# A change to a kernel

A Trainium2 kernel in raw Bass. Each change is traced through the code before it is run; then its result is given, and at the end why.

## The inputs

From the reference program:

~~~python
D_MODEL = 2048
BATCH = 1
SEQ = 256
DEPTH = 1
D_MIX = D_MODEL
D_POOL = D_MIX // 2
POOL_WINDOWS = (2, 4, 8, 16)
N_POOL_GROUPS = len(POOL_WINDOWS)
POOL_GROUP = D_POOL // N_POOL_GROUPS
D_ATTN = D_MIX - D_POOL
HEAD_DIM = 128
N_HEADS = D_ATTN // HEAD_DIM
IDX_HEADS = 16
IDX_DIM = 64
TOPK_MAX = 256
Q_BLOCK = 128
D_FF = 5632
CONV_WIDTH = 3
EPS = 1e-6
D_IN = D_POOL + 3 * D_ATTN + IDX_HEADS * IDX_DIM + IDX_DIM + IDX_HEADS
D_MIX_2 = D_MODEL
CONV_W = D_MIX_2 // 2
CONV_GROUPS = 16
GLA_HEADS = 4
GLA_DV = D_MIX_2 - CONV_W
HEAD_V = GLA_DV // GLA_HEADS
GLA_DK = GLA_DV // 2
HEAD_K = GLA_DK // GLA_HEADS
GATE_RANK = 16
GATE_TAU = 16
CHUNK = 64
CONV_K = 3
D_IN_2 = 3 * CONV_W + 2 * GLA_DK + 2 * GLA_DV + GATE_RANK
_drawn_inputs = setup_inputs
def setup_inputs(seed=0):
    out = dict(first_inputs(seed))
    for name, value in second_inputs(seed + 1).items():
        if name != "x":
            out[name + "_2"] = value
    return out
def setup_inputs(seed=0):
    import zlib
    import numpy as np
    out = dict(_drawn_inputs(seed))
    spreads = {}
    factors = {'pool_scale': 4.679,
     'q_norm_g': 8.0,
     'k_norm_g': 8.0,
     'ffn_norm_g': 4.056,
     'conv_b': 8.0,
     'b_mod_2': 4.57,
     'mix_pre_w_2': 13.27,
     'mix_post_w_2': 40.816,
     'gate_w2_2': 2.964,
     'gate_b_2': 200.0,
     'gla_norm_w_2': 200.0,
     'ffn_pre_w_2': 20.405,
     'ffn_post_w_2': 42.136}
    for name, (base, spread) in spreads.items():
        noise = np.random.default_rng([zlib.crc32(name.encode()), seed]).standard_normal(out[name].shape)
        drawn = base * np.exp(spread * noise) if base else spread * noise
        out[name] = jnp.asarray(drawn.astype(out[name].dtype))
    for name, factor in factors.items():
        out[name] = (out[name] * factor).astype(out[name].dtype)
    return out
~~~

## The kernel

This version passes the check below. Parts that the changes do not touch are left out, as marked.

~~~python
from contextlib import ExitStack
import numpy as np
import concourse.bass as bass
from concourse import mybir
F32 = mybir.dt.float32
F32R = mybir.dt.float32r
ALU = mybir.AluOpType
ACT = mybir.ActivationFunctionType
AX_X = mybir.AxisListType.X
P = 128
D = 2048
S = 256
TT = S // P
KT = D // P
# ... lines 15 to 19 left out
HD = 128
# ... lines 21 to 25 left out
GLA_DV = 256
# ... lines 27 to 31 left out
BLOCK = 512
KC = 4
CHUNK_EL = KC * BLOCK
HALF = CHUNK_EL // 2
RAW_SLOTS = 4
HL_SLOTS = 4
# ... lines 38 to 46 left out
A_ATTN, A_FFN, A_PSC, A_MPRE, A_FPRE, A_MPOST, A_GB, A_QG, A_KG, A_GLA, A_CW = 0, 16, 32, 40, 56, 72, 88, 92, 93, 94, 96
# ... lines 48 to 50 left out
XT_PIECES = ((0, 1), (1, 2), (2, 4), (4, 6), (6, 8), (8, 12), (12, 16))
XT_STARTS = {a: i for i, (a, b) in enumerate(XT_PIECES)}
# ... lines 53 to 120 left out
def two_blocks(nc, consts, x_in, xT_in, cols_in, rests, out, w):
    with ExitStack() as ctx:
# ... lines 123 to 125 left out
        def sem(name):
            if name not in sems:
                sems[name] = ctx.enter_context(nc.semaphore(name))
            return sems[name]
        raw = sb("raw", [P, RAW_SLOTS, CHUNK_EL])
        w_hi = sb("w_hi", [P, HL_SLOTS, HALF], F32R)
        w_lo = sb("w_lo", [P, HL_SLOTS, HALF], F32R)
# ... lines 133 to 168 left out
        def sm(at, n=1):
# ... lines 170 to 183 left out
        xt = reg(4096, 4096).rearrange("p (k s) -> p k s", k=KT)
        gain_first = reg(4096 - KT, KT)
# ... lines 186 to 228 left out
        a_raw = region_r[:, 10240:18432].rearrange("p (k l s) -> p k l s", k=KT, l=2)
# ... lines 230 to 241 left out
        raw_full = [sem(f"raw_full{s}") for s in range(RAW_SLOTS)]
        hi_ready = sem("hi_ready")
        lo_ready = sem("lo_ready")
# ... lines 245 to 247 left out
        act_hi = sem("act_hi")
        act_ready = sem("act_ready")
# ... lines 250 to 259 left out
        FILL = {"in1": 0, "out1": 2, "up1": 3, "in2": 5, "out2": 6, "up2": 7}
# ... lines 261 to 280 left out
        BEFORE_DOWN = {"down1": PH["up1"].pairs[-1], "down2": PH["up2"].pairs[-1]}
# ... lines 282 to 285 left out
        def _(sp):
            def slot_free(n, r=0, stride=16):
# ... lines 288 to 290 left out
                if kind == "g":
                    sp.wait_ge(lo_ready, 2 * (at + 1) + r * stride)
                else:
                    sp.wait_ge(mod_step, at + 1 + r * UNIT_OPS)
            def settled(value):
                return value if type(value) is int else sp.snap(value)
            def load_columns(n, src):
# ... lines 298 to 307 stand in the diff
                             src.rearrange("(k p) n -> p k n", p=P)).then_inc(raw_full[n % RAW_SLOTS], 16)
                if n == 2:
                    load_xT(6)
                if n == 3:
                    sp.dma_start(con[:, 0:C_LVL], consts[:, 0:C_LVL]).then_inc(sem("con_first"), 16)
            def load_xT(i):
                a, b = XT_PIECES[i]
                sp.dma_start(xt[:, a:b, :].rearrange("p k s -> p (k s)"), xT_in[:, KT + S * a:KT + S * b]).then_inc(sem(f"xt_loaded{i}"), 16)
            def load_x():
                sp.wait_ge(sem("sum_spread"), 1)
                for t in range(TT):
                    sp.dma_start(x[:, t, :], x_in[t * P:(t + 1) * P, :]).then_inc(sem("x_loaded"), 16)
            def load_mod(n, c, unit, r):
                src = w["w_mod_2"][bass.ds(settled(unit * BLOCK + c * P + r * BLOCK), P), :]
                slot_free(n, r)
                sp.dma_start(raw[:, n % RAW_SLOTS, :], src).then_inc(raw_full[n % RAW_SLOTS], 16)
            def pairs(name, wt, column, step=0, beside=None):
                ph = PH[name]
                def body(i0, i, r, layout):
                    pair = ph.pairs[i0]
                    for n, kind, at in pair_items(pair):
                        if kind == "g":
                            blk, c = divmod(at - pair.m0, 4)
                            k0 = K_ORDER[name][c] * KC * P
                            src = wt[k0:k0 + KC * P, bass.ds(settled(column(i0, blk) + step * r), BLOCK)]
                            slot_free(n, r)
                            if layout == "S":
                                k0, n0 = c % 2 * 2 * KC * P, column(i0, blk) + S * (c // 2)
                                sp.dma_start(raw[:, n % RAW_SLOTS, :].rearrange("p (k n) -> p k n", k=2 * KC),
                                             wt[k0:k0 + 2 * KC * P, n0:n0 + S].rearrange("(k p) n -> p k n", p=P)).then_inc(
                                                 raw_full[n % RAW_SLOTS], 16)
                                continue
                            load_columns(n, src)
# ... lines 341 to 344 left out
                run_pairs(sp, name, body)
            def down(name, wt):
                ph = PH[name]
                def load(n, kt, r):
                    src = wt[bass.ds(settled(kt * P), P), :]
                    slot_free(n, r)
                    sp.dma_start(raw[:, n % RAW_SLOTS, :], src).then_inc(raw_full[n % RAW_SLOTS], 16)
                for j in range(4):
                    load(ph.n0 + j, j, 0)
                with sp.Fori(0, (FT - 4) // DOWN_BODY) as r:
# ... lines 355 to 359 left out
            def load_rest(name):
                sp.dma_start(REST[name], rests[name]).then_inc(sem(f"rest_{name}"), 16)
            def load_parameters():
                load_rest("in1")
                sp.dma_start(col.rearrange("p n r -> p (n r)"), cols_in).then_inc(sem("cols_loaded"), 16)
                sp.dma_start(con[:, C_LVL:C_N], consts[:, C_LVL:C_N]).then_inc(sem("con_rest"), 16)
                sp.dma_start(c_row[:], w["c_2"].rearrange("(o d) -> o d", o=1).partition_broadcast(P)).then_inc(sem("c_loaded"), 16)
            def load_pool():
                sp.wait_ge(w_used, 2 * (PH["in1"].rest + 1))
                sp.dma_start(pool_w, w["pool_w"].rearrange("g (c p) d -> p g c d", p=P)).then_inc(sem("pool_w_loaded"), 16)
            pairs("in1", w["w_in"], lambda i, blk: IN1_STARTS[i] + BLOCK * blk, beside={RAW_SLOTS + 1: load_parameters, PH["in1"].pairs[2].n0 + 4: load_x, PH["in1"].pairs[2].n0 + 7: load_pool})
            pairs("out1", w["w_out"], lambda i, blk: 1024 * i + BLOCK * blk)
            pairs("up1", w["w_up"], lambda i, blk: BLOCK * i + F * blk, BLOCK)
            sp.wait_ge(sem("pv_done"), 4)
            sp.dma_start(gate_w2, w["gate_w2_2"]).then_inc(sem("gate_loaded"), 16)
# ... lines 375 to 380 left out
            for t in range(TT):
                for n in range(4):
                    cols = slice(BLOCK * n, BLOCK * (n + 1))
                    sp.wait_ge(sem("x_out"), 4 * t + n + 1)
                    sp.dma_start(out[t * P:(t + 1) * P, cols], x[:, t, cols]).then_inc(sem("stored"), 16)
            sp.wait_ge(sem("stored"), 16 * 4 * TT)
        @block.scalar
        def _(act):
            seq = [0]
            def link(ins):
                seq[0] += 1
                ins.then_inc(sem("act_step"), 1)
# ... lines 393 to 401 stand in the diff
                nc.scalar.activation(w_hi[:, hh % HL_SLOTS, :], raw[:, n % RAW_SLOTS, half * HALF:(half + 1) * HALF], ACT.Copy).then_inc(hi_ready, 1)
            def rest_rounds(name, cols):
                act.wait_ge(sem(f"rest_{name}"), 16)
                n_el = KT * cols // 2
                for half in range(2):
                    hh = 2 * PH[name].rest + half
                    act.wait_ge(w_used, hh - HL_SLOTS + 1)
                    nc.scalar.activation(w_hi[:, hh % HL_SLOTS, 0:n_el], REST[name][:, half * n_el:(half + 1) * n_el],
                                         ACT.Copy).then_inc(hi_ready, 1)
            def lead(name, halves=range(4)):
                for h in halves:
                    round_half(PH[name].m0 + h // 2, h % 2)
            def pairs(name, epi, narrow=0, between=None):
                ph = PH[name]
                def body(i0, i, r, layout):
                    pair = ph.pairs[i0]
                    for c in range(8):
# ... lines 419 to 423 left out
                        elif c == 1 and i0 > 0:
# ... lines 425 to 427 left out
                        elif c == 5:
# ... lines 429 to 434 left out
            def low_out_halved(name, i0, blk, sub):
# ... lines 436 to 440 left out
                nc.scalar.activation(low_half_block(name, sub), main(sub).rearrange("p (f l s) -> p f l s", f=2, l=2)[:, :, 1, :],
                                     ACT.Copy).then_inc(sem("halved_low"), 1)
# ... lines 443 to 445 left out
            flat = xt.rearrange("p k s -> p (k s)")
            def square(src, at, total):
                n = src.shape[-1]
                return nc.scalar.activation(flat[:, at:at + n], src, ACT.Square, scale=D ** -0.5, accum_out=sm(total))
# ... lines 450 to 455 left out
            def root_of_last(done, last, rest, dst):
                act.wait_ge(sem(done), 4)
                return nc.scalar.activation(sm(dst), sm(last), ACT.Sqrt, bias=sm(rest))
# ... lines 459 to 462 left out
                act.wait_ge(sem("post_ss"), n + 1)
                root_of_last(f"{('post', 'end')[n // 2]}_sq{n % 2}", LAST + 8 + n, P_RSTD + n, P_SD + n).then_inc(sem("post_sd"), 1)
            def normed_part(p, c):
                act.wait_ge(sem("rstd_ready"), 2 * p)
                cols = slice(BLOCK * c, BLOCK * (c + 1))
                nc.scalar.activation(hn[:, 1, cols], x[:, 1, cols], ACT.Copy, scale=sm(RSTD + 2 * p + 1)).then_inc(sem("hn_act"), 1)
# ... lines 469 to 500 stand in the diff
                                         ACT.Square).then_inc(sem("x_squared"), 1)
            def deviation_row():
                act.wait_ge(sem("sum_spread"), 1)
                nc.scalar.activation(rstd_row[0], side(3)[:, 0:S], ACT.Sqrt, bias=sm(EPS_AT), scale=1.0 / D).then_inc(sem("sd_row"), 1)
            def fill_up(k, gain):
                act.wait_ge(sem("turned"), k + 1)
                for kk in range(2):
                    kt = 2 * k + kk
                    nc.scalar.activation(xt_up[:, kt, :], side(k % 4)[:, S * kk:S * (kk + 1)], ACT.Copy,
                                         scale=gain[:, kt:kt + 1]).then_inc(sem("xt_up"), 1)
                act.wait_ge(sem("xt_up"), 2 * k + 2)
                nc.scalar.activation(a_raw_up[:, 2 * k:2 * k + 2, 0, :], xt_up[:, 2 * k:2 * k + 2, :], ACT.Copy).then_inc(act_hi, 1)
            def rstd_to_row():
                act.wait_ge(sem("rstd_spread"), 1)
                nc.scalar.activation(rstd_row[1], side(0)[:, 0:S], ACT.Copy).then_inc(sem("rstd_out"), 1)
            def scaled_hi(n, src, k):
                act.wait_ge(sem("xt_scaled"), 8 * n + k + 1)
                nc.scalar.activation(a_hi[:, 2 * k:2 * k + 2, :], src[:, 2 * k:2 * k + 2, :], ACT.Copy).then_inc(act_hi, 1)
            def norm(p, name, scale, shift=None):
                def evict(k):
                    act.wait_ge(sem("turned"), 8 * (p - 1) + k + 1)
                    for kk in range(2):
                        kt = 2 * k + kk
                        ins = nc.scalar.activation(xt[:, kt, :], turn_bank(p, k)[:, S * kk:S * (kk + 1)], ACT.Identity,
# ... lines 525 to 528 left out
                for k in range(KT // 2):
                    if shift is None:
                        act.wait_ge(sem("turned"), 8 * (p - 1) + k + 1)
                        for kk in range(2):
                            kt = 2 * k + kk
                            ins = nc.scalar.activation(a_hi[:, kt, :], turn_bank(p, k)[:, S * kk:S * (kk + 1)], ACT.Copy,
                                                       scale=scale[:, kt:kt + 1])
                    elif k == 0:
                        for kk in range(2):
                            act.wait_ge(sem("xt_dve"), 5 * (p - 2) + kk + 1)
                            ins = nc.scalar.activation(a_hi[:, kk, :], xt[:, kk, :], ACT.Copy)
# ... lines 540 to 547 left out
                    ins.then_inc(act_hi, 1)
# ... lines 549 to 552 left out
            def split_mixed(src, kts):
                for k in kts:
                    at = 2 * (k % 4)
                    nc.scalar.activation(a_hi[:, 2 * k:2 * k + 2, :], src[:, at:at + 2, :], ACT.Copy).then_inc(act_hi, 1)
            def epi_z(ph, blk, i0, i, r):
# ... lines 558 to 561 left out
                nc.scalar.activation(z[:, bass.ds(2 * i + blk, 1), :].rearrange("p b n -> p (b n)"), main(blk), ACT.Copy).then_inc(epi_done, 1)
            def epi_none(ph, blk, i0, i, r):
                pass
            def low_out(q, ph, blk, i0, i, r):
# ... lines 566 to 569 left out
                nc.scalar.activation(up_low[blk], quad(blk).rearrange("p (f l s) -> p f l s", f=4, l=2)[:, :, 1, :],
                                     ACT.Copy).then_inc(sem("up_low"), 1)
            def last_tap(q, ph, blk, i0, i, r, tiles):
                layer = q + 1
                dst = (c_gate, c_val)[blk]
# ... lines 575 to 587 left out
            def up(name, q, between=None):
                ph = PH[name]
                def body(i0, i, r, layout):
                    pair = ph.pairs[i0]
                    for c in range(8):
                        blk = c // 4
                        ended = (ph, 0, i0, i, r) if blk else (ph, 1, i0 - 1, i - 1, r)
                        for half in range(2):
# ... lines 596 to 598 left out
                            if i0 == 0 and blk == 0:
                                continue
# ... lines 601 to 609 left out
            def down(name, q, up_name):
                ph, ended = PH[name], (PH[up_name], 1, 10, 10, 0)
                def split_g(j, kt):
                    nc.scalar.activation(a_hi[:, j % 4, :], g[:, bass.ds(kt, 1), :].rearrange("p f s -> p (f s)"),
                                         ACT.Copy).then_inc(sem("g_hi"), 1)
# ... lines 615 to 618 left out
                lead(name, range(3))
                low_out(q, *ended)
                lead(name, range(3, 4))
# ... lines 622 to 630 left out
                        act.wait_ge(w_used, 2 * (ph.m0 + j + 1) + 16 * r)
                        split_g(j, r * DOWN_BODY + (4 + j))
                        for half in range(2):
                            round_half(ph.m0 + 4 + j, half, r, 32 if ph.unit is None else 48)
            def load_table(n):
                nc.scalar.activation(sm(SPARE + n - 1), ones[:, 0:1], ACT.Sqrt)
            def conditioning():
# ... lines 638 to 643 stand in the diff
            def rectify(n):
                K = P * (n // 8 + 1)
                act.wait_ge(sem("is_done"), n + 1)
                if n >= 2:
                    act.wait_ge(sem("relu_used"), n - 1)
                nc.scalar.activation(relu_buf[:, n % 2, :, 0:K], side(n % 4).rearrange("p (j s) -> p j s", j=2)[:, :, 0:K],
                                     ACT.Relu).then_inc(sem("relu_ready"), 1)
            def qk_out(n):
                dst, wcol = ((kT, colA(A_KG)), (qT, colA(A_QG)))[n // 4]
                b, t = divmod(n % 4, 2)
                act.wait_ge(sem("qk_turned"), n + 1)
                nc.scalar.activation(dst[:, 4 * b:4 * b + 4, t * P:(t + 1) * P], side(n % 4).rearrange("p (h s) -> p h s", h=4),
                                     ACT.Copy, scale=wcol).then_inc(sem("qkT_ready"), 1)
# ... lines 657 to 661 left out
            def probs_out(u):
                act.wait_ge(sem("p_turned"), u + 1)
                nc.scalar.activation(pT[u], side(u % 3), ACT.Copy).then_inc(sem("pT_ready"), 1)
            def attn_out(n):
                t, hg, b, _ = ATTEND[n]
                act.wait_ge(sem("pv_done"), n + 1)
                nc.scalar.activation(yT_attn[:, 4 * hg:4 * hg + 4, t * P:(t + 1) * P], side(b).rearrange("p (h s) -> p h s", h=4),
                                     ACT.Copy).then_inc(sem("yT_attn_ready"), 1)
            def pool_out(e):
                act.wait_ge(sem("pool_mixed"), e + 1)
                for f in (2 * e, 2 * e + 1):
                    nc.scalar.activation(yT_pool[:, f, :], pool_bank(e)[:, S * (f % 2):S * (f % 2 + 1)], ACT.Copy,
                                         scale=colA(A_PSC + f)).then_inc(sem("yT_pool_ready"), 1)
            def mixer1(at):
# ... lines 676 to 684 left out
                if 7 <= at < 10:
                    for k in SCALED[at - 7]:
                        scaled_hi(0, xt, k)
                if at == 11:
                    nc.scalar.activation(sm(SPARE), ones[:, 0:1], ACT.Sqrt)
                if at == 12:
                    act.wait_ge(sem("widx_turned"), 1)
                    nc.scalar.activation(sm(WIDX, TT * IDX_HEADS), side(2, TT * IDX_HEADS), ACT.Copy).then_inc(sem("widx_ready"), 1)
# ... lines 693 to 754 left out
            act.wait_ge(epi_done, blocks_before("up1"))
# ... lines 756 to 780 left out
            def row_out(q):
                act.wait_ge(sem("gains_ready"), q + 1)
                with nc.allow_non_contiguous_dma(reason="a vector from columns to a row"):
                    act.dma_start(rows[q].rearrange("(k p) -> p k", p=P), sm(GP, KT)).then_inc(sem("row_out"), 16)
# ... lines 785 to 787 left out
            def mixer2(at):
# ... lines 789 to 791 left out
                if at == 8:
                    act.wait_ge(sem("gate_loaded"), 16)
                    act.wait_ge(sem("stack_zero"), 1)
                    for row in (0, 64):
                        nc.scalar.activation(w_stack[row:row + GATE_RANK, :], gate_w2, ACT.Copy).then_inc(sem("gate_hi"), 1)
                if at == 10:
                    act.wait_ge(w_used, 2 * (PH["in2"].rest + 1))
                    for row in (0, 32):
                        nc.scalar.activation(a_stack[row:row + GATE_RANK, :], side(0)[0:GATE_RANK, 0:S], ACT.Copy).then_inc(sem("alrT_hi"), 1)
# ... lines 801 to 819 left out
                if at in (39, 43):
                    b = (at - 39) // 4
                    act.wait_ge(sem("ccx_ready"), b + 1)
                    for f in range(4 * b, 4 * b + 4):
                        nc.scalar.activation(cx[:, f, :], cc[:, f, :], ACT.Copy, scale=colA(A_CW + 16 + f)).then_inc(sem("mix_tap"), 1)
                if at == 39:
                    act.wait_ge(sem("o_done"), 1)
                    nc.scalar.activation(o_gla.rearrange("p t h e -> p (t h e)"), ps[:, SIDE:SIDE + 2048], ACT.Copy).then_inc(sem("o_out"), 1)
# ... lines 828 to 843 left out
            nc.scalar.activation(a_first[:, :, 0, :], yT_gla[:, 0:2, :], ACT.Copy).then_inc(act_hi, 1)
# ... lines 845 to 889 left out
        def _(dve):
# ... lines 891 to 896 left out
            def low_half(m, half, r=0):
                n, hh = RAW_OF[m], 2 * m + half
                dve.wait_ge(hi_ready, hh + 1 + r * 16)
                v.tensor_tensor(w_lo[:, hh % HL_SLOTS, :], raw[:, n % RAW_SLOTS, half * HALF:(half + 1) * HALF],
                                w_hi[:, hh % HL_SLOTS, :].bitcast(F32), ALU.subtract).then_inc(lo_ready, 1)
            def rest_lows(name, cols):
                n_el = KT * cols // 2
                for half in range(2):
                    hh = 2 * PH[name].rest + half
                    dve.wait_ge(hi_ready, hh + 1)
                    v.tensor_tensor(w_lo[:, hh % HL_SLOTS, 0:n_el], REST[name][:, half * n_el:(half + 1) * n_el],
                                    w_hi[:, hh % HL_SLOTS, 0:n_el].bitcast(F32), ALU.subtract).then_inc(lo_ready, 1)
            def lead(name, halves=range(4)):
                for h in halves:
                    low_half(PH[name].m0 + h // 2, h % 2)
            def mod_chunk(k, r):
                n, c = RAW_OF_MOD[k], k % 4
                dve.wait_ge(raw_full[n % RAW_SLOTS], 16 * (n // RAW_SLOTS + 1) + r * 48)
# ... lines 915 to 969 left out
            def norm(p, name, scale, shift=None):
                f = FILL[name]
                def lows(k):
                    if shift is not None and k == 0:
                        dve.wait_ge(sem("shifted_hi"), p - 1)
                        v.tensor_tensor(a_lo[:, 0, :], xt[:, 0, :], a_hi[:, 0, :].bitcast(F32), ALU.subtract).then_inc(sem("shifted_lo"), 1)
                        dve.wait_ge(act_hi, 8 * f + 1)
                        v.tensor_tensor(a_lo[:, 1, :], xt[:, 1, :], a_hi[:, 1, :].bitcast(F32), ALU.subtract).then_inc(act_ready, 1)
                        return
                    dve.wait_ge(act_hi, 8 * f + k + 1)
# ... lines 980 to 990 left out
                    ins.then_inc(act_ready, 1)
# ... lines 992 to 1018 left out
            def split_mixed(name, src, kts, done):
                for n, k in enumerate(kts):
                    at = 2 * (k % 4)
                    dve.wait_ge(act_hi, 8 * FILL[name] + done + n + 1)
                    v.tensor_tensor(a_lo[:, 2 * k:2 * k + 2, :], src[:, at:at + 2, :], a_hi[:, 2 * k:2 * k + 2, :].bitcast(F32),
                                    ALU.subtract).then_inc(act_ready, 1)
# ... lines 1025 to 1046 left out
            def tap(q, ph, blk, i0, i, r, j):
                row = ((4, 5), (7, 8))[q][j]
                shift = 2 - j
                dst = (c_gate, c_val)[blk]
# ... lines 1051 to 1091 left out
            def down(name, q, up_name):
                ph, up_ph = PH[name], PH[up_name]
                def split_g(j, kt, r):
                    dve.wait_ge(sem("g_hi"), FT * q + j + 1 + DOWN_BODY * r)
                    v.tensor_tensor(a_lo[:, j % 4, :], g[:, bass.ds(kt, 1), :].rearrange("p f s -> p (f s)"),
                                    a_hi[:, j % 4, :].bitcast(F32), ALU.subtract).then_inc(sem("g_split"), 1)
                for j in range(4):
                    split_g(j, j, 0)
                lead(name, range(3))
                up_add(q, up_ph, 1, 10, 10, 0)
                lead(name, range(3, 4))
# ... lines 1103 to 1110 left out
                with dve.Fori(0, (FT - 4) // DOWN_BODY) as r:
                    for n, kind, at in down_items(ph):
                        if kind == "m":
                            mod_chunk(at, r)
                            continue
                        split_g(at - ph.m0, r * DOWN_BODY + (at - ph.m0), r)
                        for half in range(2):
                            low_half(at, half, r)
            def fill_first(name):
# ... lines 1120 to 1150 stand in the diff
                link(v.tensor_tensor(squares[:, at:at + 1024], squares[:, at:at + 1024], squares[:, at + 1024:at + 2048], ALU.add))
                if n:
                    link(v.tensor_tensor(squares[:, 0:1024], squares[:, 0:1024], squares[:, 2048:3072], ALU.add))
                    v.tensor_tensor(squares[:, 0:BLOCK], squares[:, 0:BLOCK], squares[:, BLOCK:2 * BLOCK], ALU.add).then_inc(sem("squares_added"), 1)
            def first_rstd():
                dve.wait_ge(sem("sd_row"), 1)
# ... lines 1157 to 1160 left out
            def scaled(n, src, k):
                dve.wait_ge(sem("rstd_out"), n + 1)
                if n == 0:
                    for kt in (2 * k, 2 * k + 1):
                        ins = v.scalar_tensor_tensor(out=xt[:, kt, :], in0=xt[:, kt, :], scalar=gain_first[:, kt:kt + 1], in1=rstd_row[0],
# ... lines 1166 to 1168 left out
                v.tensor_tensor(src[:, 2 * k:2 * k + 2, :], src[:, 2 * k:2 * k + 2, :], rstd_row[n].unsqueeze(1).to_broadcast([P, 2, S]),
                                ALU.mult).then_inc(sem("xt_scaled"), 1)
            def scaled_lo(n, src, k):
                dve.wait_ge(act_hi, 8 * (FILL[("in1", "up1")[n]] + 1) + k + 1)
                v.tensor_tensor(a_lo[:, 2 * k:2 * k + 2, :], src[:, 2 * k:2 * k + 2, :], a_hi[:, 2 * k:2 * k + 2, :].bitcast(F32),
                                ALU.subtract).then_inc(act_ready, 1)
            def fill_up(k):
                dve.wait_ge(act_hi, 8 * FILL["up1"] + k + 1)
                v.tensor_tensor(a_raw_up[:, 2 * k:2 * k + 2, 1, :], xt_up[:, 2 * k:2 * k + 2, :],
                                a_raw_up[:, 2 * k:2 * k + 2, 0, :].bitcast(F32), ALU.subtract).then_inc(act_ready, 1)
# ... lines 1179 to 1189 left out
            def index_sum(n):
                t, b = divmod(n, 8)
# ... lines 1192 to 1220 left out
            def soft_shift(u):
# ... lines 1222 to 1229 left out
                v.tensor_tensor(s, s, sm(MX, nh).unsqueeze(2).to_broadcast([P, nh, K]), ALU.subtract).then_inc(sem("sm_ready"), 1)
# ... lines 1231 to 1237 left out
            def mixer1(at):
# ... lines 1239 to 1275 left out
                if at in (19, 26):
                    n = (at - 19) // 7
                    dve.wait_ge(sem("qk_sq"), n + 1)
                    src = (kT, qT)[n].rearrange("p h s -> p (h s)").rearrange("p (n d) -> p n d", d=HD)
# ... lines 1280 to 1282 left out
                if at in (25, 27, 28):
                    first = {25: 1, 27: 3, 28: 5}[at]
# ... lines 1285 to 1311 left out
            dve.wait_ge(w_used, 2 * PH["up1"].m0)
# ... lines 1313 to 1329 left out
            def scales(at, wcols, first):
                dve.wait_ge(sem("modc_ready"), first // 4 + 4)
# ... lines 1332 to 1366 left out
            def level_diff(n):
# ... lines 1368 to 1372 left out
                else:
                    v.tensor_copy(xg[:, :, P:S], bb[:, :, P:S])
                    v.tensor_tensor(xg[:, :, 0:P], bb[:, :, 0:P], bb[:, :, P - 1:P].to_broadcast([P, GLA_HEADS, P]),
                                    ALU.subtract).then_inc(sem("lvl_diff"), 1)
                    return
                v.tensor_tensor(reg(A1, 1024).rearrange("p (c s) -> p c s", s=2 * s), b4,
                                b4[:, :, s - 1:s].to_broadcast([P, 512 // s, 2 * s]), ALU.subtract).then_inc(sem("lvl_diff"), 1)
# ... lines 1380 to 1453 left out
            def gains(wcols, first):
                dve.wait_ge(sem("modc_ready"), first // 4 + 4)
                if first > 32:
                    dve.wait_ge(sem("row_out"), 16)
                v.tensor_tensor(sm(GP, KT), modc[:, first:first + KT], wcols, ALU.mult).then_inc(sem("gains_ready"), 1)
            def mixer2(at):
                if at == 9:
                    dve.wait_ge(sem("gate_hi"), 2)
                    v.tensor_tensor(w_stack[32:32 + GATE_RANK, :], gate_w2, w_stack[0:GATE_RANK, :].bitcast(F32),
                                    ALU.subtract).then_inc(sem("gate_lo"), 1)
                if at == 10:
                    dve.wait_ge(sem("alrT_hi"), 2)
                    v.tensor_tensor(a_stack[64:64 + GATE_RANK, :], side(0)[0:GATE_RANK, 0:S], a_stack[0:GATE_RANK, :].bitcast(F32),
                                    ALU.subtract).then_inc(sem("alrT_ready"), 1)
# ... lines 1468 to 1494 left out
            dve.wait_ge(act_hi, 8 * FILL["out2"] + 1)
            v.tensor_tensor(a_first[:, :, 1, :], yT_gla[:, 0:2, :], a_first[:, :, 0, :].bitcast(F32), ALU.subtract).then_inc(act_ready, 1)
# ... lines 1497 to 1563 left out
        def _(pool):
# ... lines 1565 to 1573 left out
            for n, win_size in enumerate(WINDOWS):
# ... lines 1575 to 1586 left out
                gp.tensor_tensor(dT[:, 2 * n:2 * n + 2, :], mean, u, ALU.subtract).then_inc(sem("d_ready"), 1)
# ... lines 1588 to 1600 left out
        def _(pe):
            mmul = nc.tensor.matmul
            def three(dst, lhs_hi, lhs_lo, rhs_hi, rhs_lo, start, stop):
                mmul(dst, lhs_hi, rhs_hi, start=start, stop=False, skip_group_check=True)
                mmul(dst, lhs_hi, rhs_lo, start=False, stop=False, skip_group_check=True)
                return mmul(dst, lhs_lo, rhs_hi, start=False, stop=stop, skip_group_check=True)
            def rest(name, cols):
                a = a_raw if name == "in1" else a_hl
                for half in range(2):
                    hh = 2 * PH[name].rest + half
                    pe.wait_ge(lo_ready, hh + 1)
                    for kk in range(KT // 2):
                        kt = KT // 2 * half + kk
                        wc = slice(kk * cols, (kk + 1) * cols)
                        mm = three(side(0)[0:cols, 0:S], w_hi[:, hh % HL_SLOTS, wc], w_lo[:, hh % HL_SLOTS, wc], a[:, kt, 0, :],
                                   a[:, kt, 1, :], kt == 0, kt == KT - 1)
                    mm.then_inc(w_used, 1)
            def half_T(dst, hh, kts, first, last, tiles=range(TT), a=None):
                for kk, kt in enumerate(kts):
                    hi, lo = (a_hi[:, kt, :], a_lo[:, kt, :]) if a is None else (a[:, kk, 0, :], a[:, kk, 1, :])
                    for t in tiles:
                        tok = slice(t * P, (t + 1) * P)
                        wc = slice(kk * BLOCK, (kk + 1) * BLOCK)
                        mm = three(dst[:, t * BLOCK:(t + 1) * BLOCK], hi[:, tok], lo[:, tok],
                                   w_hi[:, hh % HL_SLOTS, wc], w_lo[:, hh % HL_SLOTS, wc],
                                   first and kk == 0, last and kk == len(kts) - 1)
                return mm
            def half_W(dst, hh, kts, first, last, pair_done=None):
                a = a_hl if hh >= 16 else a_raw
                for kk, kt in enumerate(kts):
                    if pair_done and kk:
                        pe.wait_ge(act_ready, pair_done)
# ... lines 1633 to 1639 stand in the diff
                    for ft in range(4):
                        wc = slice(kk * BLOCK + ft * P, kk * BLOCK + (ft + 1) * P)
                        mm = three(dst[:, ft * S:(ft + 1) * S], w_hi[:, hh % HL_SLOTS, wc], w_lo[:, hh % HL_SLOTS, wc],
                                   a[:, kt, 0, :], a[:, kt, 1, :], first and kk == 0 and ft % 2 == 0, last and kk == len(kts) - 1)
                return mm
            def first_tile(dst):
                def four(weights, l, start):
# ... lines 1647 to 1653 stand in the diff
                four(w_hi, 1, False)
                pe.wait_ge(sem("w_tile_low"), 1)
                four(w_lo, 0, False)
            def half_M(dst, hh, kts, first, last, r, a=a_hl, bank_free=None, pair_done=None):
                def columns(kk, ft):
                    return slice(kk * BLOCK + ft * P, kk * BLOCK + (ft + 1) * P)
                def rounded():
                    tiles = [(kk, ft) for kk in range(len(kts)) for ft in range(4)]
                    if bank_free:
                        tiles.sort(key=lambda tile: tile[1] == 3)
                    for n, (kk, ft) in enumerate(tiles):
                        if pair_done and n == 4:
                            pe.wait_ge(act_ready, pair_done)
                        if bank_free and n == 6:
                            pe.wait_ge(epi_done, bank_free)
                        mm = mmul(dst[:, BLOCK * ft:BLOCK * (ft + 1)], w_hi[:, hh % HL_SLOTS, columns(kk, ft)],
                                  a[:, kts[kk], :, :].rearrange("p l s -> p (l s)"), start=first and kk == 0,
                                  stop=last and kk == len(kts) - 1, skip_group_check=True)
                    return mm
                def remaining():
                    pe.wait_ge(lo_ready, hh + 1 + 16 * r)
                    for kk, kt in enumerate(kts):
                        for ft in range(4):
                            mm = mmul(dst[:, BLOCK * ft + S:BLOCK * (ft + 1)], w_lo[:, hh % HL_SLOTS, columns(kk, ft)], a[:, kt, 0, :],
                                      start=False, stop=False, skip_group_check=True)
                    return mm
                if hh % 2 == 0:
                    rounded()
                    return remaining()
                remaining()
                return rounded()
            def half_S(dst, hh, kts, first, last):
                def columns(kk, ft):
                    return slice(kk * S + ft * P, kk * S + (ft + 1) * P)
                def rounded():
                    for kk, kt in enumerate(kts):
                        for ft in range(2):
                            mm = mmul(dst[:, BLOCK * ft:BLOCK * (ft + 1)], w_hi[:, hh % HL_SLOTS, columns(kk, ft)],
                                      a_hl[:, kt, :, :].rearrange("p l s -> p (l s)"), start=first and kk == 0,
                                      stop=last and kk == len(kts) - 1, skip_group_check=True)
                    return mm
                def remaining():
                    pe.wait_ge(lo_ready, hh + 1)
                    for kk, kt in enumerate(kts):
                        for ft in range(2):
                            mm = mmul(dst[:, BLOCK * ft + S:BLOCK * (ft + 1)], w_lo[:, hh % HL_SLOTS, columns(kk, ft)], a_hi[:, kt, :],
                                      start=False, stop=False, skip_group_check=True)
                    return mm
                if hh % 2 == 0:
                    rounded()
                    return remaining()
                remaining()
                return rounded()
            def by_tokens(name, pair):
                for t in range(TT):
                    for c in (2, 3):
                        for half in range(2):
                            hh = 2 * (pair.m0 + 4 + c) + half
                            if t == 0:
                                pe.wait_ge(lo_ready, hh + 1)
# ... lines 1714 to 1723 left out
            def pairs(name, narrow=0, between=None, summed=None, norm=None):
                ph = PH[name]
                f = FILL[name]
                def body(i0, i, r, layout):
                    pair = ph.pairs[i0]
                    for blk in range(2):
                        b = pair.b0 + blk
                        if layout == "M":
                            n = summed + 2 * i0 + blk
                            if name == "up1" and i0 == 0 and blk == 0:
                                pe.wait_ge(epi_done, pair.b0 - 1)
                                pe.wait_ge(sem("x1_new"), 1)
                            elif i0 == 0:
# ... lines 1737 to 1739 left out
                        elif b >= 2:
                            pe.wait_ge(epi_done, b - 1 + 2 * r)
                        if layout == "T" and blk == 0 and (halved(name, i0 - 1) or i0 == 0 and name == "out2"):
                            pe.wait_ge(sem("halved_first"), halved_before("in2" if name == "out2" else name, 6 if name == "out2" else i0, 0))
                        if layout == "S" and halved_before(name, i0, blk):
                            pe.wait_ge(sem("halved_first"), halved_before(name, i0, blk))
                        tail = name in ("out1", "out2") and i0 == 1 and blk == 1
# ... lines 1747 to 1759 stand in the diff
                                if layout == "S":
                                    if c == 2 and half == 0:
                                        pe.wait_ge(epi_done, b)
                                    kts = [2 * KC * (c % 2) + KC * half + kk for kk in range(KC)]
                                    mm = half_S(main(c // 2), hh, kts, c % 2 + half == 0, c % 2 + half == 2)
                                elif layout == "M":
                                    early = name == "up1" and i0 == 0
                                    mm = half_M(quad(blk), hh, kts, begin, end, r, a_raw_up if early else a_hl,
                                                pair.b0 if early and blk == 0 and begin else None, pair_done)
                                elif name == "out2" and begin:
                                    mm = half_T(main(blk), hh, kts, begin, end, a=a_first)
                                elif layout == "W":
# ... lines 1772 to 1775 left out
                                if norm is not None and i0 == 0 and blk == 0 and c < 2:
                                    for k in LATE[norm][2 * c + half]:
                                        if norm == 1:
                                            turn_block(k)
                                            continue
# ... lines 1781 to 1791 left out
            def down(name, q):
                ph = PH[name]
                def half_down(j, half, r, tiles=range(TT)):
                    hh = 2 * (ph.m0 + j) + half
                    pe.wait_ge(lo_ready, hh + 1 + 16 * r)
                    for t in tiles:
                        for n in range(2):
                            at = t * D + half * HALF + n * BLOCK
                            tok = slice(t * P, (t + 1) * P)
                            wc = slice(n * BLOCK, (n + 1) * BLOCK)
                            mm = three(ps[:, at:at + BLOCK], a_hi[:, j % 4, tok], a_lo[:, j % 4, tok], w_hi[:, hh % HL_SLOTS, wc],
# ... lines 1803 to 1825 left out
                for t in range(TT):
                    tok = slice(t * P, (t + 1) * P)
                    for n in range(4):
                        bank = ps[:, t * D + n * BLOCK:t * D + (n + 1) * BLOCK]
                        wc = slice(n % 2 * BLOCK, (n % 2 + 1) * BLOCK)
                        for j in last:
# ... lines 1832 to 1835 left out
                            if t == 0 and n % 2 == 0:
                                pe.wait_ge(lo_ready, 2 * (ph.m0 + j) + n // 2 + 1)
# ... lines 1838 to 1851 left out
            def turn_block(k):
                pe.wait_ge(epi_done, blocks_before("out1") + (k // 2 + 1 if k < 6 else 4))
                if k >= 4:
                    pe.wait_ge(act_ready, 8 * FILL["up1"] + k - 3)
# ... lines 1856 to 1860 left out
            def turn(p, t, ks):
                for k in ks:
                    if t == 0:
                        pe.wait_ge(sem("hn_dve"), 4 * (p - 2) + (3 if p == 3 and k > 3 else k // 4 + 1))
                        if turned_there(p, k) >= 0:
                            pe.wait_ge(act_ready, 8 * (0, 0, 5, 7)[p] + turned_there(p, k) + 1)
# ... lines 1867 to 2026 left out
            def mixer2(at):
# ... lines 2028 to 2038 left out
                if at == 37:
                    pe.wait_ge(sem("lvl_sum"), len(LEVELS))
                    sc = reg(A5, 1024).rearrange("p (h t i) -> p h t i", h=GLA_HEADS, t=TT)
                    for t in range(TT):
                        for h in range(GLA_HEADS):
                            dst = side(2 * t, 1024)[:, GLA_DV * h:GLA_DV * (h + 1)]
# ... lines 2045 to 2081 left out
def kernel(**inputs):
# ... lines 2083 to 2097 left out
    xT_in = dram("in_xT", np.concatenate([columns(v["attn_norm_g"]), by_rows_of_tiles(x.reshape(S, D).T)], axis=1))
# ... lines 2099 to 2107 left out
~~~

## The check

Each version is built for the chip and then run in the instruction-level simulator with its race detector on. The run must end, and the outputs must be finite and agree with the reference within bounds. A version can fail by a data race, a semaphore race, a deadlock, NaN or inf, wrong values, a read of memory that it has not written, or a refusal by the build. The simulator fills memory that was never written with NaN and refuses most reads of bytes that still belong to an earlier tile. The race detector takes semaphore waits and drains, with what follows from them, as order. Queue order serves between TensorE's matmuls and transposes, except in the row-tile case below; on another engine it does not order a compute instruction's write after an earlier compute instruction's read, whatever the distance. It also counts as data races, when nothing orders them, two engines on one PSUM bank and 32-partition quadrant, reads included; two matmuls from different row tiles of one tiling mode into one bank and quadrant; and two Pool instructions in which different Q7 cores both read or both write the same 16 partitions, the cores being counted from each operand's start partition. A wait on an engine's compute instruction covers its earlier compute instructions. Most reads of SBUF or PSUM bytes last written under another tensor's name are refused, padding included.

## Change 1, to the kernel above

~~~diff
--- before.py
+++ after.py
@@ -298,10 +298,11 @@
                 if n < 2:
                     dst = raw[:, n, :].rearrange("p (k n) -> p k n", k=KC)
                     src = src.rearrange("(k p) n -> p k n", p=P)
-                    for kk in ((0, 1), (1, 2)) if n == 0 else ((0, 2),):
-                        sp.dma_start(dst[:, slice(*kk), :], src[:, slice(*kk), :]).then_inc(sem(f"raw_part{n}{kk[0]}"), 16)
-                        load_xT({(0, 1): 1, (1, 2): 2, (0, 2): 4}[kk])
-                    sp.dma_start(dst[:, 2:4, :], src[:, 2:4, :]).then_inc(raw_full[n], 16)
+                    for kk in range(3 - n):
+                        sp.dma_start(dst[:, kk, :], src[:, kk, :]).then_inc(sem(f"raw_part{n}{kk}"), 16)
+                    if n == 1:
+                        load_xT(4)
+                    sp.dma_start(dst[:, 3 - n:4, :], src[:, 3 - n:4, :]).then_inc(raw_full[n], 16)
                     load_xT(3 + 2 * n)
                     return
                 sp.dma_start(raw[:, n % RAW_SLOTS, :].rearrange("p (k n) -> p k n", k=KC),
@@ -393,9 +394,7 @@
                 act.wait_ge(sem("act_step"), seq[0])
             def round_half(m, half, r=0, raw_add=0):
                 n, hh = RAW_OF[m], 2 * m + half
-                if hh == 2:
-                    act.wait_ge(sem("raw_part10"), 16)
-                elif half == 0 or hh in (1, 3):
+                if half == 0 or hh == 3:
                     act.wait_ge(raw_full[n % RAW_SLOTS], 16 * (n // RAW_SLOTS + 1) + r * raw_add)
                 if hh >= HL_SLOTS:
                     act.wait_ge(w_used, hh - HL_SLOTS + 1 + r * 16)
@@ -469,32 +468,26 @@
             def fill_first(name):
                 def rounded(kt):
                     return nc.scalar.activation(a_raw[:, kt, 0, :], xt[:, kt, :], ACT.Copy, scale=gain_first[:, kt:kt + 1])
-                first = slice(0, BLOCK)
-                act.wait_ge(sem("xt_loaded0"), 16)
-                rounded(0).then_inc(sem("hi_tile"), 1)
-                act.wait_ge(sem("raw_part00"), 16)
-                nc.scalar.activation(w_hi[:, 0, first], raw[:, 0, first], ACT.Copy).then_inc(sem("w_tile"), 1)
-                act.wait_ge(sem("raw_part01"), 16)
-                nc.scalar.activation(w_hi[:, 0, BLOCK:HALF], raw[:, 0, BLOCK:HALF], ACT.Copy).then_inc(hi_ready, 1)
-                act.wait_ge(sem("xt_loaded1"), 16)
-                rounded(1).then_inc(act_hi, 1)
-                act.wait_ge(raw_full[0], 16)
-                for kk in range(2):
+                for kt in range(6):
+                    h, kk = divmod(kt, 2)
+                    if kt == 3:
+                        act.wait_ge(raw_full[0], 16)
+                    else:
+                        act.wait_ge(sem(f"raw_part{kt // 4}{kt % 4}"), 16)
                     part = slice(BLOCK * kk, BLOCK * (kk + 1))
-                    nc.scalar.activation(w_hi[:, 1, part], raw[:, 0, HALF + BLOCK * kk:HALF + BLOCK * (kk + 1)],
+                    nc.scalar.activation(w_hi[:, h, part], raw[:, h // 2, BLOCK * (kt % 4):BLOCK * (kt % 4 + 1)],
                                          ACT.Copy).then_inc(hi_ready if kk else sem("w_tile"), 1)
-                    if kk == 0:
-                        act.wait_ge(sem("xt_loaded2"), 16)
-                    rounded(2 + kk).then_inc(act_hi if kk else sem("hi_tile"), 1)
-                for k in range(2, KT // 2):
-                    if k == 2:
-                        lead(name, (k,))
+                    if kt == 0:
+                        continue
+                    if kt in XT_STARTS:
+                        act.wait_ge(sem(f"xt_loaded{XT_STARTS[kt]}"), 16)
+                    rounded(kt).then_inc(act_hi if kk else sem("hi_tile"), 1)
+                for k in range(3, KT // 2):
                     if 2 * k in XT_STARTS:
                         act.wait_ge(sem(f"xt_loaded{XT_STARTS[2 * k]}"), 16)
                     rounded(2 * k)
                     rounded(2 * k + 1).then_inc(act_hi, 1)
-                    if k > 2:
-                        lead(name, (k,))
+                    lead(name, (k,))
             def squares_of_x(pairs_of_k):
                 for k in pairs_of_k:
                     nc.scalar.activation(squares[:, BLOCK * k:BLOCK * (k + 1)], xt[:, 2 * k:2 * k + 2, :].rearrange("p k s -> p (k s)"),
@@ -638,6 +631,9 @@
                 act.wait_ge(sem("c_loaded"), 16)
                 nc.scalar.activation(c_row[:], c_row[:], ACT.Silu).then_inc(sem("c_act"), 1)
             act.dma_start(region[:, 4096 - KT:4096 + S], xT_in[:, 0:KT + S]).then_inc(sem("xt_loaded0"), 16)
+            for i in (1, 2):
+                a, b = XT_PIECES[i]
+                act.dma_start(xt[:, a:b, :].rearrange("p k s -> p (k s)"), xT_in[:, KT + S * a:KT + S * b]).then_inc(sem(f"xt_loaded{i}"), 16)
             act.wait_ge(sem("eps_set"), 1)
             nc.scalar.activation(sm(SD + 8), sm(EPS_AT), ACT.Sqrt)
             fill_first("in1")
@@ -1120,31 +1116,25 @@
                 def remaining(kt):
                     return v.scalar_tensor_tensor(out=a_raw[:, kt, 1, :], in0=xt[:, kt, :], scalar=gain_first[:, kt:kt + 1],
                                                   in1=a_raw[:, kt, 0, :].bitcast(F32), op0=ALU.mult, op1=ALU.subtract)
-                first = slice(0, BLOCK)
-                for h in range(2):
-                    at = HALF * h
-                    if h == 0:
-                        dve.wait_ge(sem("hi_tile"), 1)
-                        remaining(0).then_inc(sem("first_ready"), 1)
-                    dve.wait_ge(sem("w_tile"), h + 1)
-                    v.tensor_tensor(w_lo[:, h, first], raw[:, 0, at:at + BLOCK], w_hi[:, h, first].bitcast(F32),
-                                    ALU.subtract).then_inc(sem("w_tile_low"), 1)
-                    if h == 1:
-                        dve.wait_ge(sem("hi_tile"), 2)
-                        remaining(2).then_inc(sem("first_ready"), 1)
-                    dve.wait_ge(hi_ready, h + 1)
-                    v.tensor_tensor(w_lo[:, h, BLOCK:HALF], raw[:, 0, at + BLOCK:at + HALF], w_hi[:, h, BLOCK:HALF].bitcast(F32),
-                                    ALU.subtract).then_inc(lo_ready, 1)
-                    dve.wait_ge(act_hi, h + 1)
-                    remaining(2 * h + 1).then_inc(act_ready, 1)
-                for k in range(2, KT // 2):
-                    if k == 2:
-                        lead(name, (k,))
+                dve.wait_ge(sem("xt_loaded0"), 16)
+                v.tensor_scalar(a_raw[:, 0, 0, :], xt[:, 0, :], gain_first[:, 0:1], None, ALU.mult).then_inc(sem("first_hi"), 1)
+                dve.wait_ge(sem("first_hi"), 1)
+                remaining(0).then_inc(sem("first_ready"), 1)
+                for kt in range(6):
+                    h, kk = divmod(kt, 2)
+                    dve.wait_ge(hi_ready if kk else sem("w_tile"), h + 1)
+                    part = slice(BLOCK * kk, BLOCK * (kk + 1))
+                    v.tensor_tensor(w_lo[:, h, part], raw[:, h // 2, BLOCK * (kt % 4):BLOCK * (kt % 4 + 1)], w_hi[:, h, part].bitcast(F32),
+                                    ALU.subtract).then_inc(lo_ready if kk else sem("w_tile_low"), 1)
+                    if kt == 0:
+                        continue
+                    dve.wait_ge(act_hi if kk else sem("hi_tile"), h + kk)
+                    remaining(kt).then_inc(act_ready if kk else sem("first_ready"), 1)
+                for k in range(3, KT // 2):
                     dve.wait_ge(act_hi, k + 1)
                     remaining(2 * k)
                     remaining(2 * k + 1).then_inc(act_ready, 1)
-                    if k > 2:
-                        lead(name, (k,))
+                    lead(name, (k,))
             def add_squares(n):
                 at = 2048 * n
                 dve.wait_ge(sem("x_squared"), 4 * (n + 1))
@@ -1633,7 +1623,7 @@
                     if hh == 0 and kk == 0:
                         first_tile(dst)
                         continue
-                    if hh < 2:
+                    if hh < 3:
                         pe.wait_ge(lo_ready if kk else sem("first_ready"), hh + 1)
                         if kk:
                             pe.wait_ge(act_ready, hh + 1)
@@ -1647,7 +1637,7 @@
                     for ft in range(4):
                         mmul(dst[:, ft * S:(ft + 1) * S], weights[:, 0, ft * P:(ft + 1) * P], a_raw[:, 0, l, :], start=start and ft % 2 == 0,
                              stop=False, skip_group_check=True)
-                pe.wait_ge(sem("hi_tile"), 1)
+                pe.wait_ge(sem("first_hi"), 1)
                 pe.wait_ge(sem("w_tile"), 1)
                 four(w_hi, 0, True)
                 pe.wait_ge(sem("first_ready"), 1)
@@ -1747,13 +1737,13 @@
                         for c in range(2 if tail else BLOCK_CHUNKS):
                             for half in range(2):
                                 hh = 2 * (pair.m0 + 4 * blk + c) + half
-                                if hh > 1:
+                                if hh > 2:
                                     pe.wait_ge(hi_ready if layout in ("M", "S") and half == 0 else lo_ready, hh + 1 + 16 * r)
                                 pair_done = None
                                 if norm in (2, 3) and i0 + blk + c + half == 0:
                                     pair_done = 8 * f + 1
                                     pe.wait_ge(sem("shifted_lo"), norm - 1)
-                                elif hh > 1 and blk == 0 and (i0 == 0 or name in ("in1", "up1") and i0 == 1):
+                                elif hh > 2 and blk == 0 and (i0 == 0 or name in ("in1", "up1") and i0 == 1):
                                     pe.wait_ge(act_ready, 8 * (f + i0) + 2 * c + half + 1)
                                 kts = [KC * K_ORDER[name][c] + 2 * half + kk for kk in range(2)]
                                 begin, end = c + half == 0, c == BLOCK_CHUNKS - 1 and half == 1
~~~

### Trace

1. The hunks, in order.
- SP `load_columns`: chunk 0 becomes three one-tile DMAs on `raw_part00`, `raw_part01`, `raw_part02`, plus tile 3 on `raw_full[0]`. Chunk 1 becomes `raw_part10`, `raw_part11`, plus tiles 2 and 3 on `raw_full[1]`. SP no longer loads xT pieces 1 and 2.
- ACT `round_half`: the `hh == 2` case goes; the waits are now for `half == 0 or hh == 3`.
- ACT `fill_first`: a loop over kt 0..5 writes `w_hi` slots 0..2 and `a_raw` hi tiles 1..5; the wait on `xt_loaded0` and `rounded(0)` go.
- ACT prologue: two more DMAs load xT pieces 1 and 2.
- DVE `fill_first`: it makes `a_raw[:, 0, 0, :]` itself (`first_hi`), then loops over kt 0..5.
- PE `half_W`: the bound goes from `hh < 2` to `hh < 3`.
- PE `first_tile`: it waits on `first_hi` in place of `hi_tile`.
- PE `pairs`: both bounds go from `hh > 1` to `hh > 2`.

2. SP, chunk 0. `range(3 - n)` gives kk = 0, 1, 2, and `dst[:, 3 - n:4, :]` is tile 3. Chunk 1 gives kk = 0, 1, then tiles 2:4. Each chunk has all four tiles once. Pieces 3, 4 and 5 are still loaded by SP (`load_xT(3 + 2 * n)` is 3, then 5; `load_xT(4)` at n = 1) and 6 at n = 2. Pieces 0, 1 and 2 come from ACT. Source and destination slices are both 128 by 512. Every piece has one writer and one semaphore, so this closes.

3. ACT loop by hand.
- kt 0: waits `raw_part00`, writes slot 0 columns 0:512, `w_tile` 1, then `continue`.
- kt 1: waits `raw_part01`, slot 0 columns 512:1024, `hi_ready` 1; waits `xt_loaded1`; `rounded(1)`, `act_hi` 1.
- kt 2: waits `raw_part02`, reads raw columns 1024:1536, slot 1, `w_tile` 2; waits `xt_loaded2`; `rounded(2)`, `hi_tile` 1.
- kt 3: waits `raw_full[0]`, `hi_ready` 2; `rounded(3)`, `act_hi` 2. Piece 2 covers tiles 2 and 3.
- kt 4: waits `raw_part10`, slot 2, `w_tile` 3; waits `xt_loaded3`; `hi_tile` 2.
- kt 5: waits `raw_part11`, `hi_ready` 3; `act_hi` 3.
- k 3: waits `xt_loaded4`, rounds tiles 6 and 7, `act_hi` 4; `lead(name, (3,))` is hh 3, waits `raw_full[1]`, `hi_ready` 4. At k 4, hh 4 waits `w_used` >= 1.
The raw operands and the xt tiles are each waited for. `rounded` has one more operand, taken in the next step.

4. Who orders the gains? `rounded(kt)` reads `scale=gain_first[:, kt:kt + 1]`. `gain_first = reg(4096 - KT, KT)` is written by `act.dma_start(region[:, 4096 - KT:4096 + S], xT_in[:, 0:KT + S]).then_inc(sem("xt_loaded0"), 16)`. The earlier code held every `rounded` behind `act.wait_ge(sem("xt_loaded0"), 16)`. That line is removed and ACT gets no other wait on it: kt 0 leaves at `continue`, so index 0 of `XT_STARTS` is never consulted.

Could another ACT wait carry the order before `rounded(1)`? The printed ones are `eps_set`, `raw_part00`, `raw_part01` and `xt_loaded1`. The raw parts are SP DMAs, and no printed SP line before them waits on `xt_loaded0`. `eps_set` precedes a Sqrt of the epsilon column; its producer is left out, and its name gives no tie to this DMA. `xt_loaded1` belongs to a different DMA on the ACT queue, writing tile 1 only.

Does issue order on that queue serve? The Trainium skill, on its DMA page, states that completion is not FIFO per issuing engine and that two DMAs through one engine are not ordered; a DMA's full semaphore count shows that its data landed. Piece 1's 16 therefore says nothing firm about piece 0. ACT having issued the DMA itself does not make its later activation wait either. DVE's new wait on `xt_loaded0` orders DVE, but inside `fill_first` ACT waits on nothing from DVE or PE until hh 4 asks for `w_used`. So `rounded(1)` to `rounded(9)` read gain columns that an unordered DMA writes. This is a fault on the printed lines.

5. DVE. `dve.wait_ge(sem("xt_loaded0"), 16)` precedes the `tensor_scalar` from `xt[:, 0, :]` and `gain_first[:, 0:1]`, both SBUF, with a per-partition scalar. `first_hi` is waited for before `remaining(0)` reads the result, which meets the skill's same-engine read-after-write rule. In the loop: kt 1 waits `hi_ready` 1 and `act_hi` 1, and raises `lo_ready` 1 and `act_ready` 1; kt 2 waits `w_tile` 2 and `hi_tile` 1, `first_ready` 2; kt 3 has 2 throughout; kt 4 waits `w_tile` 3 and `hi_tile` 2, `first_ready` 3; kt 5 has 3 throughout. The `hi_tile` count starts at tile 2 now, and `h + kk` gives 1 and 2, which fits. k 3 waits `act_hi` 4. No cycle appears, because ACT does not wait on DVE here.

6. PE. `first_tile` waits `first_hi` for the hi tile, `w_tile` 1, then `first_ready` 1 and `w_tile_low` 1. hh 0 kk 1 waits `lo_ready` 1 and `act_ready` 1. hh 1 kk 0 waits `first_ready` 2, a DVE instruction after the low weight part, so both the weights and the activations are covered. hh 2 kk 0 waits `first_ready` 3; kk 1 waits `lo_ready` 3 and `act_ready` 3. hh 3 falls to the general waits, `lo_ready` 4 and `act_ready` 4. The two bounds agree, so none is skipped.

7. Slot reuse. The printed `slot_free` line waits `lo_ready` in counts of two per chunk; slot 0 needs 2, raised by DVE after kt 3, and slot 1 needs 4, after hh 3. All low-part reads precede those on DVE, and ACT's reads are waited for through `w_tile` and `hi_ready`. This closes.

8. Weighing. The counts, slots and PE waits hold. The one open access is ACT's read of `gain_first` in `rounded(1)`, concurrent with the DMA of `xt_loaded0`. It is unordered on every schedule, and is met at the start of the run. A detector that took DMAs on one queue as completing in order would accept `xt_loaded1` as cover, which is the main way to a pass. If the DMA landed late the values would also be bad, but the race is reported first. The forecast is a data race on the gain columns.

Verdict before the run: it fails with a data race (chance of passing: 27 in 100).

### Result

The version passed the check. It also gave the right result on a Trainium2 chip.

## Why change 1 passed

A near version failed with a semaphore race:

~~~text
SemaphoreRace: Activation (I-1116) increments semaphore 138:hi_tile from 1 to 2 and is not ordered after DVE (I-3761)'s wait for it >= 1, which can be met by DVE (I-3759) (incremented it to 1) and also by this update: on hardware the wait may pass after either.
~~~

From that version to this one:

~~~diff
--- before.py
+++ after.py
@@ -1118,6 +1118,6 @@
                                                   in1=a_raw[:, kt, 0, :].bitcast(F32), op0=ALU.mult, op1=ALU.subtract)
                 dve.wait_ge(sem("xt_loaded0"), 16)
-                v.tensor_scalar(a_raw[:, 0, 0, :], xt[:, 0, :], gain_first[:, 0:1], None, ALU.mult).then_inc(sem("hi_tile"), 1)
-                dve.wait_ge(sem("hi_tile"), 1)
+                v.tensor_scalar(a_raw[:, 0, 0, :], xt[:, 0, :], gain_first[:, 0:1], None, ALU.mult).then_inc(sem("first_hi"), 1)
+                dve.wait_ge(sem("first_hi"), 1)
                 remaining(0).then_inc(sem("first_ready"), 1)
                 for kt in range(6):
@@ -1129,5 +1129,5 @@
                     if kt == 0:
                         continue
-                    dve.wait_ge(act_hi if kk else sem("hi_tile"), h + 1)
+                    dve.wait_ge(act_hi if kk else sem("hi_tile"), h + kk)
                     remaining(kt).then_inc(act_ready if kk else sem("first_ready"), 1)
                 for k in range(3, KT // 2):
@@ -1638,5 +1638,5 @@
                         mmul(dst[:, ft * S:(ft + 1) * S], weights[:, 0, ft * P:(ft + 1) * P], a_raw[:, 0, l, :], start=start and ft % 2 == 0,
                              stop=False, skip_group_check=True)
-                pe.wait_ge(sem("hi_tile"), 1)
+                pe.wait_ge(sem("first_hi"), 1)
                 pe.wait_ge(sem("w_tile"), 1)
                 four(w_hi, 0, True)
~~~

The riskiest change is ACT's `rounded(1)`, which reads `gain_first` after its wait on `xt_loaded0` has gone. What remains is the wait on `xt_loaded1`. Both loads are issued by ACT, piece 0 first, and both put 128 partitions in SBUF from `xT_in`, so each should use k = 16 engines. The DMA page of the Trainium skill says that a semaphore increment lands only after every earlier write from its SDMA engine. The full 16 for piece 1 therefore covers piece 0 on all 16 engines. That this is also how the detector accepted the read is likely; no message names that pair.

The near run shows a second danger. There DVE's tile 0 product and ACT's `rounded(2)` both raised `hi_tile`. The message has DVE raising it to 1, DVE (I-3761) waiting for 1, and ACT (I-1116) raising it to 2 without being ordered after that wait. No printed ACT wait orders that update after DVE's increment either, so by the message either update may meet the wait. The wait is likely the one before `remaining(0)`.

Here `first_hi` carries DVE's product, for DVE and PE alike, so `hi_tile` has ACT as its only producer. The wait `h + kk` then asks for 1 at kt 2 and 2 at kt 4, which are ACT's first and second increments.

The trace in hindsight. Step 4 went wrong at "Piece 1's 16 therefore says nothing firm about piece 0." It took the skill's "completion is not FIFO" without its condition: the example there is a later k = 1 DMA against an earlier k = 16 one. It never counted k for the two loads. `region[:, 4096 - KT:4096 + S]` and `xt[:, a:b, :]` both span 128 partitions, and ACT issues both before `fill_first`, so the strongly ordered increments cover the earlier writes. The skill's warning that two DMAs are not ordered concerns a DMA reading what an earlier one writes; here ACT waits for the later one's full count.

Step 8 repeated the error as "unordered on every schedule", though it named the cover that likely held. Step 5 recounted `hi_tile` correctly but did not ask who else raises it. One producer per wait is what separates this version from the near one.

To carry over. When a DMA's own wait is removed, count the engines k of that DMA and of a later one on the same SP or ACT queue whose full count is still awaited: equal k = 16 gives cover, a smaller later k does not. When a producer moves to another engine, check that its semaphore has no increments left from the old engine that could meet the same wait.
